# A change to a kernel

A Trainium2 kernel in raw Bass. Each change is traced through the code before it is run; then its result is given, and at the end why.

## The inputs

From the reference program:

~~~python
D_MODEL = 1024
BATCH = 1
SEQ = 256
DEPTH = 4
CHUNK = 64
N_MIXERS = 3
N_LAYERS_A = (DEPTH + 2) // 3
N_LAYERS_B = (DEPTH + 1) // 3
N_LAYERS_C = DEPTH // 3
RMS_EPS = 1e-6
N_MOD = 6
D_FF = -(-8 * D_MODEL // (3 * 256)) * 256
M_D_INNER = 2 * D_MODEL
M_HEAD_DIM = 64
M_HEADS = M_D_INNER // M_HEAD_DIM
M_GROUPS = 8
M_D_STATE = 128
M_D_CONV = 4
M_CONV_DIM = M_D_INNER + 2 * M_GROUPS * M_D_STATE
M_D_IN_PROJ = M_D_INNER + M_CONV_DIM + M_HEADS
R_HEAD_DIM = 64
R_HEADS = D_MODEL // R_HEAD_DIM
R_DECAY_LORA = max(32, int(round(1.8 * D_MODEL ** 0.5 / 32)) * 32)
R_AAA_LORA = max(32, int(round(1.8 * D_MODEL ** 0.5 / 32)) * 32)
R_GATE_LORA = max(32, int(round(0.6 * D_MODEL ** 0.8 / 32)) * 32)
R_GN_EPS = 64e-5
F_HEAD_DIM = 64
F_HEADS = D_MODEL // F_HEAD_DIM
Q_BLOCK = 128
kernel_name = 'hybrid_ssd_rwkv7_fox_adaln_trunk'
~~~

The reference program's inputs, by name, type and shape:

~~~text
x: float32 [1, 256, 1024]
c: float32 [1, 1024]
ada_w: float32 [4, 1024, 6144]
ada_b: float32 [4, 6144]
norm1_w: float32 [4, 1024]
norm2_w: float32 [4, 1024]
ffn_w1: float32 [4, 1024, 2816]
ffn_w3: float32 [4, 1024, 2816]
ffn_w2: float32 [4, 2816, 1024]
m_in_w: float32 [2, 1024, 6176]
m_conv_w: float32 [2, 4, 4096]
m_conv_b: float32 [2, 4096]
m_dt_bias: float32 [2, 32]
m_A_log: float32 [2, 32]
m_D: float32 [2, 32]
m_norm_w: float32 [2, 2048]
m_out_w: float32 [2, 2048, 1024]
r_mix: float32 [1, 6, 1024]
r_w_rkv: float32 [1, 3, 1024, 1024]
r_w0: float32 [1, 1024]
r_w1: float32 [1, 1024, 64]
r_w2: float32 [1, 64, 1024]
r_a0: float32 [1, 1024]
r_a1: float32 [1, 1024, 64]
r_a2: float32 [1, 64, 1024]
r_g1: float32 [1, 1024, 160]
r_g2: float32 [1, 160, 1024]
r_k_k: float32 [1, 1024]
r_k_a: float32 [1, 1024]
r_r_k: float32 [1, 16, 64]
r_lnx_w: float32 [1, 1024]
r_lnx_b: float32 [1, 1024]
r_out_w: float32 [1, 1024, 1024]
f_qkvf_w: float32 [1, 1024, 3088]
f_fgate_b: float32 [1, 16]
f_q_norm_w: float32 [1, 64]
f_k_norm_w: float32 [1, 64]
f_out_w: float32 [1, 1024, 1024]
~~~

## The kernel

This version passes the check below. Parts that the changes do not touch are left out, as marked.

~~~python
from contextlib import ExitStack
import math
import numpy as np
import concourse.bass as bass
from concourse import mybir
ALU = mybir.AluOpType
ACT = mybir.ActivationFunctionType
AX = mybir.AxisListType
F32 = mybir.dt.float32
F32R = mybir.dt.float32r
P = 128
D = 1024
S = 256
DEPTH = 4
KD = D // P
TT = S // P
NB = 512
DFF = 2816
KF = DFF // P
M_IN = 2048
M_KT = M_IN // P
# ... lines 22 to 36 left out
UNITS = 5
# ... lines 38 to 47 left out
NVEC = _at
NVT = -(-NVEC // P)
N_ROWS = 9
VEC_LAYOUT = {"c": "a d -> (a d)", "norm1_w": "a d -> (a d)", "norm2_w": "a d -> (a d)", "m_conv_w": "a b d -> (a b d)",
              "m_conv_b": "a d -> (a d)", "m_norm_w": "a d -> (a d)", "r_mix": "a b d -> (a b d)", "r_r_k": "a b d -> (a b d)"}
for _n in ("r_w0", "r_a0", "r_k_k", "r_k_a", "r_lnx_w", "r_lnx_b"):
    VEC_LAYOUT[_n] = "a d -> (a d)"
def vector_parts():
    out = []
    for name, n in VECTORS:
        r = 0
        while r < n:
            at = COL[name] + r
            m = min(n - r, P - at % P)
            out.append((name, r, m, at % P, at // P))
            r += m
    return out
def trunk(nc, t, out):
    with ExitStack() as ctx:
        def sb(name, shape):
            return ctx.enter_context(nc.sbuf_tensor(name, shape, F32))
        def sem(name):
            return ctx.enter_context(nc.semaphore(name))
        base = -(-nc.sbuf_base // 32) * 32
# ... lines 72 to 74 left out
        assert nc.sbuf_base == base + 4 * (ARENA + KD * S)
        def part(name, off, *shape):
            return nc.alloc_sbuf_tensor_at(name, [P, *shape], F32R, offset=base + 4 * off)
        x = sb("x", [P, TT, D])
        ring = sb("ring", [P, RING, SLOT])
        gate = sb("gate", [P, 2, D])
        vcol = sb("vcol", [P, NVEC])
        mcol = sb("mcol", [P, 32])
        nsc = sb("nsc", [P, 2, KD])
        ident = sb("ident", [P, P])
# ... lines 85 to 87 left out
        after = sb("after", [P, P])
# ... lines 89 to 93 left out
        small = sb("small", [P, 8])
        epsc = sb("epsc", [P, 3])
        dskip = sb("dskip", [P, 2, M_KT])
        qkw = sb("qkw", [P, 2])
        rowb = sb("rowb", [P, 160])
        pend = sb("pend", [P, KD, NC])
        w_hi = ctx.enter_context(nc.sbuf_tensor("w_hi", [P, UNITS, UNIT], F32R))
        w_lo = ctx.enter_context(nc.sbuf_tensor("w_lo", [P, UNITS, UNIT], F32R))
# ... lines 102 to 105 left out
        g_hi = part("g_hi", 2048, KF, S)
        g_lo = part("g_lo", 7680, KF, S)
# ... lines 108 to 111 left out
        psum_acc = [ctx.enter_context(nc.psum_tensor(f"psum_acc{i}", [P, NB], F32)) for i in range(4)]
        psum_act = [ctx.enter_context(nc.psum_tensor(f"psum_act{i}", [P, NB], F32)) for i in range(2)]
        psum_dve = [ctx.enter_context(nc.psum_tensor(f"psum_dve{i}", [P, NB], F32)) for i in range(2)]
# ... lines 115 to 125 left out
        vrow = carve(8192, NVT, P)
        xn = carve(0, TT, D)
        gx = carve(13312, 3, NB)
# ... lines 129 to 136 left out
        zs = carve(15360, 2, NB)
# ... lines 138 to 140 left out
        fv = carve(4096, TT, D)
        fsq = carve(8192, 2, NB)
        frs = carve(9216, 2, NB)
# ... lines 144 to 163 left out
        r_hgS = sb("r_hgS", [P, 2, S])
        act_full, act_free = sem("act_bank_full"), sem("act_bank_free")
        dve_full, dve_free = sem("dve_bank_full"), sem("dve_bank_free")
        acc_full, acc_free = sem("acc_full"), sem("acc_free")
        act_step, dve_step, pool_step = sem("act_step"), sem("dve_step"), sem("pool_step")
        landed = [sem(f"slot_landed{i}") for i in range(RING)]
# ... lines 170 to 175 stand in the diff
        consts, vec_landed, x_landed, row_landed = sem("consts"), sem("vectors_landed"), sem("x_landed"), sem("rows_landed")
        cond_ready, mod_ready = sem("cond_ready"), sem("mod_ready")
        x_ready, rstd_ready, xn_ready = sem("x_ready"), sem("rstd_ready"), sem("xn_ready")
        wdt_landed = sem("narrow_weight_landed")
        dt_raw, dt_e, dt_done = sem("dt_raw"), sem("dt_e"), sem("dt_done")
        xbc_silu, seg_ready, decay_ready, gmat_ready = sem("xbc_silu"), sem("seg_ready"), sem("decay_ready"), sem("gmat_ready")
        z_ready, yz_ready, sq_ready, rs_ready, yn_ready = (sem("z_ready"), sem("yz_ready"), sem("sq_ready"),
                                                          sem("rs_ready"), sem("yn_ready"))
        yn_done = sem("yn_done")
        f_sq, f_rs, f_qk = sem("fox_sq"), sem("fox_rs"), sem("fox_qk_ready")
        f_max, f_exp, f_norm = sem("fox_max"), sem("fox_exp"), sem("fox_norm")
        xs_ready = sem("rwkv_xs_ready")
        r_v2a, r_a2v = sem("rwkv_dve_to_act"), sem("rwkv_act_to_dve")
        r_v2p, r_a2p, ns_ready = sem("rwkv_dve_to_pe"), sem("rwkv_act_to_pe"), sem("rwkv_ns_ready")
        out_landed = sem("out_landed")
# ... lines 191 to 204 left out
        def load_ada(l, i):
            m, k = divmod(i, 4)
            add(("ada", l, i), (slice(0, SLOT), t["ada_w"][l][256 * k:256 * k + 256, m * D:(m + 1) * D].rearrange(
                "(k p) n -> p k n", p=P), P, D))
        def load_cols(how, key, w, n0):
            how(key, (slice(0, SLOT), rows(w, n0, 256), P, 256))
        def load_down(how, key, w, i):
            how((*key, i), (slice(0, SLOT), w[256 * i:256 * i + 256, :].rearrange("(k p) n -> p k n", p=P), P, D))
        def load_ffn(l):
            pending = list(range(NADA)) if l + 1 < DEPTH else []
            for i in range(KF // 2):
                for m, w in enumerate(("ffn_w1", "ffn_w3")):
# ... lines 217 to 225 left out
        for l in range(DEPTH):
# ... lines 227 to 238 left out
            elif l % 3 == 1:
                add(("lora",), (slice(0, 512), rows(t["r_w1"][0], 0, LORA), P, LORA),
                    (slice(512, 1024), rows(t["r_a1"][0], 0, LORA), P, LORA),
                    (slice(1024, 2048), t["r_w2"][0], (0, 64), 0),
                    (slice(1024, 2048), t["r_a2"][0], (64, 128), 0))
                add(("g1",), (slice(0, 1280), rows(t["r_g1"][0], 0, LORA_G), P, LORA_G))
# ... lines 245 to 247 left out
                add(("g2",), (slice(0, 1024), t["r_g2"][0, 0:128], (0, 128), 0),
                    (slice(1024, 2048), t["r_g2"][0, 128:160], (0, 32), 0))
# ... lines 250 to 265 left out
        for n, parts in enumerate(loads):
            total[n % RING] += 16 * len(parts)
            arrive_at.append(total[n % RING])
        n_vec_dmas = len(vector_parts())
# ... lines 270 to 277 left out
        def _(pe):
# ... lines 279 to 308 left out
            def next_unit():
                u = count["unit"]
                count["unit"] += 1
                pe.wait_ge(split_ready, u + 1)
# ... lines 313 to 319 left out
            def down(key, nk, lhs, ready=None, splits=True):
                d = count["down"]
                count["down"] += 1
                if d:
                    pe.wait_ge(acc_free, 4 * d)
# ... lines 325 to 379 left out
            def columns(pieces):
# ... lines 381 to 385 left out
            def modulation_a(l):
                pe.wait_ge(ada_used, NADA * l + 8)
                columns((0, 1))
            def modulation_b(l):
                pe.wait_ge(ada_used, NADA * (l + 1))
                for m in (2, 5):
                    for nh in range(2):
                        b = open_bank("dve")
                        close_bank("dve", mm(b[:, :], ones[:, :], ada[:, m * D + nh * NB:m * D + (nh + 1) * NB]))
                columns((3, 4))
            norms = [0]
            def norm(l, which):
                note(("norm", l, which))
                for j in range(4):
                    who = ("act", "dve")[j % 2]
                    b = open_bank(who)
                    for u in range(2):
                        for tt in range(TT):
                            if j == 0 and u == 0:
                                pe.wait_ge(xn_ready, 2 * norms[0] + tt + 1)
# ... lines 406 to 411 left out
                else:
                    count["split norms"] = count.get("split norms", 0) + 1
                    pe.wait_ge(h_split, 4 * count["split norms"])
            def ffn(l):
# ... lines 416 to 419 left out
                down(("down2", l), KF, lambda k, tt: (g_hi[:, k, tt * P:(tt + 1) * P], g_lo[:, k, tt * P:(tt + 1) * P]),
                     lambda k: pe.wait_ge(g_split, KF // 2 * l + k // 2 + 1))
# ... lines 422 to 527 left out
            def rwkv():
# ... lines 529 to 596 left out
                for B in range(4):
                    def gram(q, lh, rh):
                        pr = slice(64 * q, 64 * q + 64)
                        b = open_bank("dve")
                        for i in range(2):
                            for tt in range(TT):
                                ts = slice(tt * P, (tt + 1) * P)
# ... lines 604 to 657 left out
                for c in range(NC):
                    tt, par = c // 2, c % 2
                    pr = slice(64 * par, 64 * par + 64)
                    cs = slice(c * CH, (c + 1) * CH)
                    if c:
                        read_out("dve", jobs["dve"])
                    for q in range(2):
                        qr = slice(64 * q, 64 * q + 64)
# ... lines 666 to 670 left out
                    for q in range(2):
                        qr = slice(64 * q, 64 * q + 64)
# ... lines 673 to 698 left out
                for j in range(4):
                    b = open_bank("dve")
                    close_bank("dve", mm(b[:, :], halves[:, :], arena[:, 12288 + NB * j:12288 + NB * (j + 1)]))
                for j in range(4):
                    pe.wait_ge(r_a2p, 4 + j + 1)
                    b = open_bank("act")
                    close_bank("act", mm(b[:, :], halves[:, :], arena[:, NB * j:NB * (j + 1)]))
                n = arrive(pe, ("g2",))
                for j in range(4):
                    b = open_bank("dve")
                    for u in range(2):
                        cc = slice((2 * j + u) * P, (2 * j + u + 1) * P)
                        mm(b[:, u * S:(u + 1) * S], slot(n)[:, 0:1024][:, cc], r_hgS[:, 0, :], True, False)
                        last = mm(b[:, u * S:(u + 1) * S], slot(n)[0:32, 1024:2048][:, cc], r_hgS[0:32, 1, :], False, True)
                    close_bank("dve", last)
# ... lines 714 to 728 stand in the diff
                    rwkv()
                else:
                    fox()
                if l == 0:
                    modulation_b(0)
                norm(l, 1)
# ... lines 735 to 750 stand in the diff
            def give(ins):
                job[0] += 1
                ins.then_inc(dve_free, 1)
                dve.wait_ge(dve_free, job[0])
            def flat(v):
                return v.rearrange("p a b -> p (a b)")
            def col(name, i, n=1):
                return vcol[:, COL[name] + i:COL[name] + i + n]
            def wide(name, i, n=KD):
                return col(name, i, n).unsqueeze(2).broadcast_to([P, n, S])
            def adaln(l, i):
                n = arrive(dve, ("ada", l, i))
                m, k4 = divmod(i, 4)
                if i == 0 or i == 8:
# ... lines 765 to 775 stand in the diff
                            dve.wait_ge(dve_step, counts["dve_step"] - (1 - k if hf == 0 else 1))
                release[n] = (ada_used, NADA * l + i + 1)
            at = {"load": 0, "unit": 0}
            keys = list(key_of)
            def stream(until):
                if not rwkv_done[0]:
                    until = min(until, before_rwkv)
                while at["load"] < len(loads):
                    n = at["load"]
                    if n in unit_of:
                        while at["unit"] < unit_of[n] + 2:
                            u = at["unit"]
                            if u >= until:
                                return
                            dve.wait_ge(hi_ready, u + 1)
                            raw = unit_view(n, u - unit_of[n])
                            o = w_lo[:, u % UNITS, :]
# ... lines 793 to 799 stand in the diff
                        if u_next(n) > until:
                            return
                        adaln(*keys[n][1:])
                    at["load"] += 1
            def u_next(n):
                while n < len(loads) and n not in unit_of:
# ... lines 806 to 808 left out
            def modulation_a(l):
                b = take()
                give(V.tensor_copy(mcol[:, 0:16], b[:, 0:16]))
                tell(V.scalar_tensor_tensor(out=nsc[:, 0, :], in0=mcol[:, 8:16], scalar=1.0,
                                            in1=col("norm1_w", l * KD, KD), op0=ALU.add, op1=ALU.mult), mod_ready)
            def modulation_b(l):
                for g in range(2):
                    for nh in range(2):
                        b = take()
                        give(V.tensor_scalar(gate[:, g, nh * NB:(nh + 1) * NB], b[:, :], 1.0, None, ALU.add))
                b = take()
                give(V.tensor_copy(mcol[:, 16:32], b[:, 0:16]))
                tell(V.scalar_tensor_tensor(out=nsc[:, 1, :], in0=mcol[:, 24:32], scalar=1.0,
                                            in1=col("norm2_w", l * KD, KD), op0=ALU.add, op1=ALU.mult), mod_ready)
            norms = [0]
            split_norms = [0]
# ... lines 825 to 832 stand in the diff
                        b = take()
                        for u in range(2):
                            k = 2 * j + u
                            ins = V.tensor_scalar(hT[:, k, :], b[:, u * S:(u + 1) * S], nsc[:, which, k:k + 1],
                                                  mcol[:, 16 * which + k:16 * which + k + 1], ALU.mult, ALU.add)
                            give(ins) if u else tell(ins)
                        if splits:
                            tell(V.tensor_copy(flat(h_hi2[which][:, 2 * j:2 * j + 2, :]), flat(hT[:, 2 * j:2 * j + 2, :])))
                    elif splits:
                        dve.wait_ge(h_hi_ready, 2 * split_norms[0] + j // 2 + 1)
                    if splits:
                        v = slice(2 * j, 2 * j + 2)
                        tell(V.tensor_tensor(flat(h_lo[:, v, :]), flat(hT[:, v, :]), flat(h_hi2[which][:, v, :]).bitcast(F32), ALU.subtract), h_split)
                if splits:
                    split_norms[0] += 1
            def split_narrow(i, width):
                dve.wait_ge(wdt_landed, 16 * i)
                tell(V.tensor_copy(wn_hi[:, :, 0:width], wnar[:, :, 0:width]))
                tell(V.tensor_tensor(wn_lo[:, :, 0:width], wnar[:, :, 0:width], wn_hi[:, :, 0:width].bitcast(F32), ALU.subtract), wn_split)
            res = [0]
            def residual(g):
                for tt in range(TT):
                    for nh in range(2):
                        b = psum_acc[2 * tt + nh]
                        dve.wait_ge(acc_full, 4 * res[0] + 2 * tt + nh + 1)
                        tell(V.tensor_tensor(b[:, :], b[:, :], gate[:, g, nh * NB:(nh + 1) * NB], ALU.mult))
                        xs = x[:, tt, nh * NB:(nh + 1) * NB]
                        tell(V.tensor_tensor(xs, xs, b[:, :], ALU.add), acc_free)
                res[0] += 1
            def ffn(l):
                f0 = first_unit("up", l, 0, 0)
# ... lines 864 to 870 stand in the diff
                    b = take()
                    dve.wait_ge(act_free, mark[("ffn", l)][0] + i + 1)
                    give(V.tensor_tensor(gx[:, i % 3, :], gx[:, i % 3, :], b[:, :], ALU.mult))
                    if i:
                        low(i - 1)
                low(KF // 2 - 1)
                stream(first_unit("down2", l, 0) + KF + UNITS - 1)
                residual(1)
            def mamba(o):
# ... lines 880 to 885 stand in the diff
                for j in range(16):
                    stream(f0 + 2 * j + UNITS)
                    b = take()
                    for tap in range(4):
                        sft = 3 - (3 - tap)
                        for u in range(2):
                            c = 2 * j + u
                            w = col("m_conv_w", o * 128 + (3 - tap) * 32 + c)
                            if tap == 0:
                                ins = V.tensor_scalar(xbcT[:, c, :], b[:, u * S:(u + 1) * S], w, col("m_conv_b", o * 32 + c),
                                                      ALU.mult, ALU.add)
                            else:
                                ins = V.scalar_tensor_tensor(out=xbcT[:, c, sft:S], in0=b[:, u * S:(u + 1) * S - sft], scalar=w,
                                                             in1=xbcT[:, c, sft:S], op0=ALU.mult, op1=ALU.add)
                            give(ins) if (tap == 3 and u == 1) else tell(ins)
                dve.wait_ge(dt_e, o + 1 if o == 0 else 3)
                tell(V.scalar_tensor_tensor(out=dtv[:, 3], in0=dtv[:, 0], scalar=0.0, in1=dtv[:, 2], op0=ALU.max, op1=ALU.add))
                tell(V.scalar_tensor_tensor(out=dtv[:, 4], in0=dtv[:, 3], scalar=-1.0,
                                            in1=rowb[:, 64 + o * 32:96 + o * 32].unsqueeze(1).broadcast_to([P, TT, M_H]),
                                            op0=ALU.mult, op1=ALU.mult))
                for j in range(8):
                    b = take()
                    for tt in range(TT):
                        ins = V.tensor_tensor(xd[:, tt, 256 * j:256 * j + 256].rearrange("p (h d) -> p h d", h=4),
                                              b[:, tt * 256:(tt + 1) * 256].rearrange("p (h d) -> p h d", h=4),
                                              dtv[:, 3, tt, 4 * j:4 * j + 4].unsqueeze(2).broadcast_to([P, 4, HD]), ALU.mult)
                        give(ins) if tt else tell(ins)
# ... lines 913 to 916 left out
                def seg(h):
                    for tt in range(TT):
                        tell(V.tensor_scalar(segw[:, h % 2, tt, :], after[:, :], dtv[:, 4, tt, h:h + 1], None, ALU.mult),
                             seg_ready if tt else dve_step)
                def pair_out(p):
                    b = take()
                    give(V.scalar_tensor_tensor(out=xbcT[:, p, :], in0=xbcT[:, p, :], scalar=dskip[:, o, p:p + 1],
# ... lines 924 to 935 left out
                for g in range(M_G):
                    stream(f0 + 32 + 2 * g + UNITS)
                    dve.wait_ge(act_free, mark[("z", o)][0] + g + 1)
                    tell(V.tensor_tensor(flat(xbcT[:, 2 * g:2 * g + 2, :]), flat(xbcT[:, 2 * g:2 * g + 2, :]), zs[:, g % 2, :], ALU.mult), yz_ready)
                for g in range(M_G):
                    dve.wait_ge(rs_ready, M_G * o + g + 1)
                    for u in range(2):
                        c = 2 * g + u
                        tell(V.scalar_tensor_tensor(out=xbcT[:, c, :], in0=xbcT[:, c, :], scalar=col("m_norm_w", o * 16 + c),
                                                    in1=rsm[:, g % 2, :], op0=ALU.mult, op1=ALU.mult), yn_done if u else dve_step)
                    v = slice(2 * g, 2 * g + 2)
                    tell(V.tensor_copy(flat(y_hi[:, v, :]), flat(xbcT[:, v, :])))
                    tell(V.tensor_tensor(flat(y_lo[:, v, :]), flat(xbcT[:, v, :]), flat(y_hi[:, v, :]).bitcast(F32), ALU.subtract), yn_ready)
                stream(first_unit("mout", o, 0) + M_KT + UNITS - 1)
            def fox():
                f0 = first_unit("qkv", 0)
                split_narrow(2, R_H)
                stream(f0 + UNITS)
                b = take()
                give(V.tensor_tensor(ffv[:, 0], b[:, 0:TT * R_H].rearrange("p (t h) -> p t h", t=TT),
                                     rowb[:, 128:144].unsqueeze(1).broadcast_to([P, TT, R_H]), ALU.add))
                dve.wait_ge(dt_e, 2)
                tell(V.scalar_tensor_tensor(out=ffv[:, 3], in0=ffv[:, 0], scalar=0.0, in1=ffv[:, 2], op0=ALU.min, op1=ALU.subtract))
                for i in range(8):
                    stream(f0 + 2 * i + 2 + UNITS)
# ... lines 961 to 963 left out
                    tell(V.scalar_tensor_tensor(out=v, in0=v, scalar=qkw[:, m:m + 1], in1=frs[:, i % 2, :], op0=ALU.mult, op1=ALU.mult), f_qk)
                for i in range(4):
                    stream(f0 + 16 + 2 * i + UNITS)
# ... lines 967 to 973 left out
                def normalise(h):
                    dve.wait_ge(f_exp, h + 1)
                    tell(V.reciprocal(fst[:, 3, :, h], fst[:, 2, :, h]))
                    for blk, r in enumerate((slice(0, P), slice(P, 384))):
                        tell(V.tensor_scalar(flg[:, h % 4, r], flg[:, h % 4, r], fst[:, 3, blk, h:h + 1], None, ALU.mult), f_norm if blk else dve_step)
                seg(0)
                seg(1)
                for h in range(R_H + 4):
                    if h < R_H:
# ... lines 983 to 985 left out
                        for blk, r in enumerate((slice(0, P), slice(P, 384))):
                            ins = V.tensor_tensor_reduce(flg[:, h % 4, r], b[:, r], neg[:, r], 1.0, -3e38, ALU.add, ALU.max,
                                                         fst[:, 0, blk, h:h + 1])
                            give(ins) if blk else tell(ins)
# ... lines 990 to 994 left out
                    if h >= 4 and h % 2 == 0:
# ... lines 996 to 998 left out
                        give(V.tensor_tensor(o_lo[:, p, :], b[:, 0:256], o_hi[:, p, :].bitcast(F32), ALU.subtract))
                stream(first_unit("fout", 0) + KD + UNITS - 1)
            def rwkv():
# ... lines 1002 to 1009 left out
                for n, (mi, buf) in enumerate(zip((3, 4, 5, 0, 1, 2), (r_xsA, r_xsB) * 3)):
                    if waits[n]:
                        dve.wait_ge(act_full, waits[n])
                    for k in range(KD):
                        tell(V.scalar_tensor_tensor(out=buf[:, k, :], in0=r_dx[:, k, :], scalar=col("r_mix", mi * KD + k),
                                                    in1=hT[:, k, :], op0=ALU.mult, op1=ALU.add), xs_ready if k == KD - 1 else dve_step)
# ... lines 1016 to 1022 left out
                tell(V.tensor_tensor(r_s[:, :, :], r_dx[:, :, :], r_s[:, :, :], ALU.subtract), r_v2a)
# ... lines 1024 to 1048 left out
                def diag(src, par):
                    pr = slice(64 * par, 64 * par + 64)
                    return src[pr].rearrange("p (i t) d -> p i t d", i=2)[:, :, :, 64 * par:64 * par + 64]
                def ns(B, q, lv, s=ns_ready):
                    tell(V.tensor_tensor(wk[q][1][:, :, :], wk[q][0][:, :, :], level[:, lv, :].unsqueeze(1).broadcast_to([P, 4, P]), ALU.mult), ns_ready)
                eye = ident[:, :].unsqueeze(1).broadcast_to([P, 4, P])
                for B in range(4):
                    for q in range(2):
# ... lines 1057 to 1059 left out
                        for par in range(2):
                            pr = slice(64 * par, 64 * par + 64)
                            ms = upto_c[pr, 64 * par:64 * par + 64].unsqueeze(1).unsqueeze(1).broadcast_to([64, 2, 2, 64])
                            ins = V.tensor_tensor(own(r_Arb, B, q, pr), diag(blocks(b), par), ms, ALU.mult)
                            give(ins) if par else tell(ins)
                        for m, ms in enumerate((before_c, upto_c)):
# ... lines 1066 to 1075 left out
                    for lv in range(1, 6):
                        for q in range(2):
# ... lines 1078 to 1084 left out
                            else:
                                if B == 3 and q == 1:
                                    tell(V.memset(r_S[:, :, :], 0.0))
                                for par in range(2):
                                    pr = slice(64 * par, 64 * par + 64)
                                    ins = V.tensor_tensor(own(r_XT4, B, q, pr), diag(wk[q][3], par), diag(blocks(b), par), ALU.add)
                                    give(ins) if par else tell(ins)
                dve.wait_ge(act_free, mark["chunks"][0])
                for c in range(NC):
                    tt, par = c // 2, c % 2
                    pr = slice(64 * par, 64 * par + 64)
                    cs = slice(c * CH, (c + 1) * CH)
# ... lines 1097 to 1101 left out
                    for q in range(2):
                        b = take()
                        qr = slice(64 * q, 64 * q + 64)
                        give(V.tensor_tensor(r_k[qr, :, cs], r_k[qr, :, cs], heads8(b, qr), ALU.add))
                    b = take()
                    give(V.tensor_tensor(r_k[:, :, cs], r_k[:, :, cs], heads8(b, slice(0, P)), ALU.add))
# ... lines 1108 to 1115 left out
                for j in range(4):
                    dve.wait_ge(r_a2v, 8 + j)
                    v = flat(r_k[:, 2 * j:2 * j + 2, :])
                    tell(V.tensor_tensor(v, v, flat(r_dx[:, 2 * j:2 * j + 2, :]), ALU.mult))
                    for u in range(2):
                        k = 2 * j + u
                        tell(V.tensor_scalar(r_k[:, k, :], r_k[:, k, :], col("r_lnx_w", k), col("r_lnx_b", k), ALU.mult, ALU.add))
# ... lines 1123 to 1137 stand in the diff
                    rwkv()
                    rwkv_done[0] = True
                else:
                    fox()
                if l == 0:
                    modulation_b(0)
                residual(0)
                norm(l, 1)
# ... lines 1146 to 1152 stand in the diff
            counts = {}
            job = [0]
            def tell(ins, s=act_step):
                counts[s.name] = counts.get(s.name, 0) + 1
                ins.then_inc(s, 1)
                act.wait_ge(s, counts[s.name])
# ... lines 1159 to 1161 left out
            def give(ins):
                job[0] += 1
                ins.then_inc(act_free, 1)
                act.wait_ge(act_free, job[0])
            def flat(v):
                return v.rearrange("p a b -> p (a b)")
            def col(name, i):
                return vcol[:, COL[name] + i:COL[name] + i + 1]
# ... lines 1170 to 1172 left out
            def stream(until):
                if not rwkv_done[0]:
                    until = min(until, before_rwkv)
                while at[0] < min(until, n_units[0]):
                    u = at[0]
                    n = split_loads[u // 2]
                    if u % 2 == 0:
                        act.wait_ge(landed[n % RING], arrive_at[n])
                    if u >= UNITS:
                        act.wait_ge(*unit_release[u - UNITS])
                    o = w_hi[:, u % UNITS, :]
                    raw = unit_view(n, u % 2)
                    if len(raw.shape) == 3:
                        o = o.rearrange("p (k c) -> p k c", k=KD)
                    tell(A(o, raw, ACT.Copy), hi_ready)
                    at[0] += 1
            norms = [0]
# ... lines 1190 to 1201 stand in the diff
                    for u in range(2):
                        k = 2 * j + u
                        ins = A(hT[:, k, :], b[:, u * S:(u + 1) * S], ACT.Identity, scale=nsc[:, which, k:k + 1],
                                bias=mcol[:, 16 * which + k:16 * which + k + 1])
                        give(ins) if u else tell(ins)
                    if (l, which) != (1, 0):
                        tell(A(flat(h_hi2[which][:, 2 * j:2 * j + 2, :]), flat(hT[:, 2 * j:2 * j + 2, :]), ACT.Copy), h_hi_ready)
                norms[0] += 1
            def ffn(l):
                f0 = first_unit("up", l, 0, 0)
                def high(i):
                    act.wait_ge(dve_free, mark[("ffn", l)][1] + i + 1)
                    tell(A(flat(g_hi[:, 2 * i:2 * i + 2, :]), gx[:, i % 3, :], ACT.Copy), g_hi_ready)
                for i in range(KF // 2):
                    stream(f0 + 4 * i + UNITS)
                    b = take()
                    if i >= 3:
                        act.wait_ge(g_split, KF // 2 * l + i - 2)
                    give(A(gx[:, i % 3, :], b[:, :], ACT.Silu))
                    stream(f0 + 4 * i + 2 + UNITS)
# ... lines 1222 to 1224 left out
                stream(first_unit("down2", l, 0) + KF + UNITS - 1)
            def log1p_exp(v):
                tell(A(v[:, 1], v[:, 0], ACT.Abs))
                tell(A(v[:, 2], v[:, 1], ACT.Exp, scale=-1.0))
                tell(A(v[:, 2], v[:, 2], ACT.Ln, bias=epsc[:, 2:3]), dt_e)
            def mamba(o):
                f0 = first_unit("xbc", o, 0)
                stream(f0 + UNITS)
# ... lines 1233 to 1239 stand in the diff
                for h in range(M_H):
                    b = take()
                    if h >= 3:
                        act.wait_ge(gmat_ready, M_H * o + h - 2)
                    give(A(dec[:, h % 3, :], b[:, 0:384], ACT.Exp))
                for g in range(M_G + 1):
                    if g < M_G:
                        stream(f0 + 32 + 2 * g + UNITS)
# ... lines 1248 to 1252 left out
                        give(A(zs[:, g % 2, :], b[:, :], ACT.Silu))
                    if g:
                        act.wait_ge(yz_ready, M_G * o + g)
                        tell(A(flat(sqz[:, 2 * g - 2:2 * g, :]), flat(xbcT[:, 2 * g - 2:2 * g, :]), ACT.Square), sq_ready)
                for g in range(M_G):
# ... lines 1258 to 1260 left out
                    give(A(rsm[:, g % 2, :], b[:, 0:256], ACT.Ln, scale=1.0 / 256, bias=epsc[:, 0:1]))
                    tell(A(rsm[:, g % 2, :], rsm[:, g % 2, :], ACT.Exp, scale=-0.5), rs_ready)
                stream(first_unit("mout", o, 0) + M_KT + UNITS - 1)
            def fox():
                f0 = first_unit("qkv", 0)
                stream(f0 + UNITS)
                act.wait_ge(dve_free, mark["fox"][1] + 1)
                log1p_exp(ffv)
                def project(i):
                    b = take()
                    m, j = i // 4, i % 4
                    tell(A(fsq[:, i % 2, :], b[:, :], ACT.Square), f_sq)
                    give(A(flat(fqk[:, m, 2 * j:2 * j + 2, :]), b[:, :], ACT.Copy))
                def inv_rms(i):
# ... lines 1275 to 1277 left out
                    give(A(frs[:, i % 2, :], b[:, :], ACT.Ln, scale=1.0 / HD, bias=epsc[:, 0:1]))
                    tell(A(frs[:, i % 2, :], frs[:, i % 2, :], ACT.Exp, scale=-0.5), f_rs)
                for i in range(8):
                    stream(f0 + 2 * i + UNITS)
                    project(i)
                    stream(f0 + 2 * i + 2 + UNITS)
# ... lines 1284 to 1286 left out
                stream(f0 + 24 + UNITS - 1)
                d0 = mark["foxhead"][1]
                for h in range(R_H + 2):
                    if h < R_H:
                        act.wait_ge(f_max, h + 1)
                        for blk, r in enumerate((slice(0, P), slice(P, 384))):
                            tell(A(flg[:, h % 4, r], flg[:, h % 4, r], ACT.Exp, bias=fst[:, 1, blk, h:h + 1],
                                   accum_out=fst[:, 2, blk, h:h + 1]), f_exp if blk else act_step)
# ... lines 1295 to 1301 left out
                stream(first_unit("fout", 0) + KD + UNITS - 1)
            def rwkv():
# ... lines 1304 to 1310 left out
                for m, (dst, w) in enumerate(((r_s, "r_w0"), (r_a, "r_a0"))):
                    for j in range(4):
                        b = take()
                        for u in range(2):
                            k = 2 * j + u
                            ins = A(dst[:, k, :], b[:, u * S:(u + 1) * S], ACT.Sigmoid, bias=col(w, k))
                            give(ins) if u else tell(ins)
                for dst in (r_r, r_v):
                    for j in range(4):
                        b = take()
                        give(A(flat(dst[:, 2 * j:2 * j + 2, :]), b[:, :], ACT.Copy))
                def tokens(dst):
                    for j in range(4):
                        b = take()
                        give(A(dst[:, :, 256 * j:256 * j + 256], b[:, :].rearrange("p (t d) -> p t d", t=TT), ACT.Copy))
                tokens(r_vt)
                act.wait_ge(r_v2a, 1)
                for j in range(4):
                    tell(A(flat(r_xsB[:, 2 * j:2 * j + 2, :]), flat(r_xsA[:, 2 * j:2 * j + 2, :]), ACT.Square), r_a2p)
                for j in range(4):
                    b = take()
                    ins = A(flat(r_xsB[:, 2 * j:2 * j + 2, :]), b[:, :], ACT.Sqrt)
                    give(ins)
                    tell(A(small[:, 6:7], epsc[:, 2:3], ACT.Copy), r_a2v)
                act.wait_ge(r_v2a, 2)
                tell(A(flat(r_s), flat(r_s), ACT.Exp, scale=-E_HALF), r_a2v)
                act.wait_ge(r_v2a, 3)
                tell(A(flat(r_xsB), flat(r_dx), ACT.Exp, scale=E_HALF), r_a2v)
                tell(A(flat(r_dx), flat(r_dx), ACT.Exp, scale=-E_HALF), r_a2v)
                tokens(r_bt)
                tokens(r_kt)
                for B in range(4):
                    for q in range(2):
# ... lines 1344 to 1347 left out
                        qr = slice(64 * q, 64 * q + 64)
# ... lines 1349 to 1353 left out
                for c in range(NC):
                    pr = slice(64 * (c % 2), 64 * (c % 2) + 64)
# ... lines 1356 to 1358 left out
                for j in range(4):
                    act.wait_ge(dve_free, mark["gn"][1] + j + 1)
                    tell(A(flat(r_dx[:, 2 * j:2 * j + 2, :]), flat(r_k[:, 2 * j:2 * j + 2, :]), ACT.Square), r_a2p)
                for j in range(4):
                    b = take()
# ... lines 1364 to 1377 stand in the diff
                    mamba(l // 3)
                elif l % 3 == 1:
                    rwkv()
                    rwkv_done[0] = True
                else:
# ... lines 1383 to 1386 left out
        def _(pool):
            G = nc.gpsimd
            n = [0]
            def done(ins):
                n[0] += 1
                ins.then_inc(pool_step, 1)
# ... lines 1393 to 1417 stand in the diff
            done(G.memset(upto[:, :], 1.0))
            select(upto[:, 0:256], [[1, 256]], 0, -1)
            select(upto[:, 256:384], [[1, P]], 0, -1)
            done(G.memset(after[:, :], 1.0))
            select(after[:, :], [[-1, P]], -1, 1)
            done(G.memset(neg[:, :], 0.0))
            select(neg[:, 0:P], [[-1, P]], 0, 1, NEG)
            select(neg[:, 256:384], [[-1, P]], 0, 1, NEG)
            done(G.memset(epsc[:, 0:1], EPS))
            done(G.memset(epsc[:, 1:2], R_GN_EPS))
            done(G.memset(epsc[:, 2:3], 1.0))
            for m, dlt in ((before_c, -1), (upto_c, 0)):
                done(G.tensor_copy(m[:, :], halves[:, :]))
                select(m[:, :], [[1, P]], dlt, -1)
            for lv in range(6):
                s = 1 << lv
                done(G.memset(level[:, lv, :], 0.0))
                v = level[:, lv, :].rearrange("p (b r) -> p b r", r=2 * s)[:, :, 0:s]
                done(G.memset(v, 1.0))
                select(v, [[-2 * s, P // (2 * s)], [0, s]], -s, 1)
                select(v, [[2 * s, P // (2 * s)], [0, s]], 2 * s - 1, -1)
            G.memset(small[:, 6:8], 0.0).then_inc(consts, 1)
            for l in range(1, DEPTH):
                pool.wait_ge(acc_free, 8 * l - 4)
                if l == 1:
                    pool.dma_start(wnar[:, :, 0:R_H], t["f_qkvf_w"][0][:, 3 * D:].rearrange("(k p) n -> p k n", p=P)).then_inc(wdt_landed, 16)
                if l == 3:
                    pool.dma_start(wnar[:, :, :], t["m_in_w"][1][:, M_IN + M_XBC:].rearrange("(k p) n -> p k n", p=P)).then_inc(wdt_landed, 16)
                done(G.memset(ada[:, :], 0.0))
                pool.dma_start(ada[0:1, :], t["ada_b"][l:l + 1, :]).then_inc(ada_bias, 16)
        @block.sync
        def _(sp):
            sp.dma_start(x[:, :, :], t["x"][0].rearrange("(t p) d -> p t d", p=P)).then_inc(x_landed, 16)
            for n, parts in enumerate(loads):
                if n >= RING:
                    sp.wait_ge(*release[n - RING])
                for cols, src, who, w in parts:
                    if isinstance(who, tuple):
                        dst = slot(n)[who[0]:who[1], cols]
                    else:
                        dst = slot(n)[:, cols].rearrange("p (k c) -> p k c", c=w)
                    sp.dma_start(dst, src).then_inc(landed[n % RING], 16)
            sp.wait_ge(acc_free, 8 * DEPTH)
            sp.dma_start(out[0].rearrange("(t p) d -> p t d", p=P), x[:, :, :]).then_inc(out_landed, 16)
            sp.wait_ge(out_landed, 16)
_OUTS = [((1, S, D), 'float32')]
def kernel(**inputs):
# ... lines 1465 to 1475 left out
    for i, (shape, dtype) in enumerate(_OUTS):
# ... lines 1477 to 1481 left out
~~~

## The check

Each version is built for the chip and then run in the instruction-level simulator with its race detector on. The run must end, and the outputs must be finite and agree with the reference within bounds. A version can fail by a data race, a semaphore race, a deadlock, NaN or inf, wrong values, a read of memory that it has not written, or a refusal by the build. The simulator fills memory that was never written with NaN and refuses most reads of bytes that still belong to an earlier tile.

## Change 1, to the kernel above

~~~diff
--- before.py
+++ after.py
@@ -170,6 +170,7 @@
         ada_used, unit_used, raw_used = sem("ada_slot_used"), sem("unit_used"), sem("raw_slot_used")
         hi_ready, split_ready = sem("unit_hi_ready"), sem("unit_split_ready")
         h_hi_ready, h_split, g_hi_ready, g_split = sem("h_hi_ready"), sem("h_split"), sem("g_hi_ready"), sem("g_split")
+        ident_ready = sem("identity_ready")
         wn_split = sem("narrow_weight_split")
         ada_zero, ada_bias = sem("ada_zeroed"), sem("ada_bias_landed")
         mixer_done = sem("mixer_done")
@@ -714,15 +715,20 @@
                 freed(("g2",), "dve")
                 j0 = jobs["dve"]
                 down(("rout",), KD, lambda k, tt: r_k[:, k, tt * P:(tt + 1) * P], lambda k: read_out("dve", j0 - 3 + k // 2), False)
-            pe.wait_ge(consts, 1)
+            pe.wait_ge(ident_ready, 1)
             pe.wait_ge(vec_landed, 16 * n_vec_dmas)
             for v in range(NVT):
                 r = min(P, NVEC - v * P)
                 b = open_bank("act")
                 close_bank("act", tr(b[:, 0:r], vrow[0:r, v, :], r))
+            pe.wait_ge(consts, 1)
             modulation_a(0)
             for l in range(DEPTH):
+                if l == 1:
+                    modulation_b(l)
                 norm(l, 0)
+                if l > 1:
+                    modulation_b(l)
                 if l % 3 == 0:
                     mamba(l // 3)
                 elif l % 3 == 1:
@@ -735,16 +741,16 @@
                 ffn(l)
                 if l + 1 < DEPTH:
                     modulation_a(l + 1)
-                    modulation_b(l + 1)
         @block.vector
         def _(dve):
             V = nc.vector
             counts = {}
             job = [0]
-            def tell(ins, s=dve_step):
+            def tell(ins, s=dve_step, hold=True):
                 counts[s.name] = counts.get(s.name, 0) + 1
                 ins.then_inc(s, 1)
-                dve.wait_ge(s, counts[s.name])
+                if hold:
+                    dve.wait_ge(s, counts[s.name])
             def take():
                 dve.wait_ge(dve_full, job[0] + 1)
                 return psum_dve[job[0] % 2]
@@ -765,11 +771,13 @@
                     dve.wait_ge(ada_bias, 16 * (l + 1))
                 for k in range(2):
                     for hf in range(2):
+                        if (k, hf) == (0, 1) and counts.get("ada_slot_used"):
+                            dve.wait_ge(ada_used, counts["ada_slot_used"])
                         o = ada[:, m * D + hf * NB:m * D + (hf + 1) * NB]
                         ins = V.scalar_tensor_tensor(out=o, in0=slot(n)[:, k * D + hf * NB:k * D + (hf + 1) * NB],
                                                      scalar=col("c", 2 * k4 + k), in1=o, op0=ALU.mult, op1=ALU.add)
                         if k == 1 and hf == 1:
-                            tell(ins, ada_used)
+                            tell(ins, ada_used, hold=False)
                         else:
                             counts["dve_step"] = counts.get("dve_step", 0) + 1
                             ins.then_inc(dve_step, 1)
@@ -793,7 +801,7 @@
                             hi = w_hi[:, u % UNITS, :].bitcast(F32)
                             if len(raw.shape) == 3:
                                 o, hi = (v.rearrange("p (k c) -> p k c", k=KD) for v in (o, hi))
-                            tell(V.tensor_tensor(o, raw, hi, ALU.subtract), split_ready)
+                            tell(V.tensor_tensor(o, raw, hi, ALU.subtract), split_ready, hold=False)
                             at["unit"] += 1
                         release[n] = (split_ready, unit_of[n] + 2)
                     elif keys[n][0] == "ada":
@@ -825,8 +833,8 @@
             def norm(l, which):
                 norms[0] += 1
                 splits = (l, which) != (1, 0)
-                dve.wait_ge(rstd_ready, norms[0])
                 for tt in range(TT):
+                    dve.wait_ge(rstd_ready, 2 * norms[0] - 1 + tt)
                     tell(V.tensor_scalar(xn[:, tt, :], x[:, tt, :], small[:, 4 + tt:5 + tt], None, ALU.mult), xn_ready)
                 for j in range(4):
                     if j % 2:
@@ -864,7 +872,7 @@
                 def low(i):
                     v = slice(2 * i, 2 * i + 2)
                     dve.wait_ge(g_hi_ready, KF // 2 * l + i + 1)
-                    tell(V.tensor_tensor(flat(g_lo[:, v, :]), gx[:, i % 3, :], flat(g_hi[:, v, :]).bitcast(F32), ALU.subtract), g_split)
+                    tell(V.tensor_tensor(flat(g_lo[:, v, :]), gx[:, i % 3, :], flat(g_hi[:, v, :]).bitcast(F32), ALU.subtract), g_split, hold=False)
                 stream(f0 + UNITS)
                 for i in range(KF // 2):
                     stream(f0 + 4 * i + 2 + UNITS)
@@ -880,6 +888,8 @@
                 f0 = first_unit("xbc", o, 0)
                 split_narrow(1 if o == 0 else 3, M_H)
                 stream(f0 + UNITS)
+                if o == 0:
+                    dve.wait_ge(consts, 1)
                 b = take()
                 give(V.tensor_tensor(dtv[:, 0], b[:, 0:TT * M_H].rearrange("p (t h) -> p t h", t=TT),
                                      rowb[:, o * 32:o * 32 + 32].unsqueeze(1).broadcast_to([P, TT, M_H]), ALU.add))
@@ -1123,15 +1133,17 @@
                     tell(V.tensor_tensor(v, v, flat(r_v[:, 2 * j:2 * j + 2, :]), ALU.add))
                     b = take()
                     give(V.tensor_tensor(v, v, b[:, :], ALU.mult))
-            dve.wait_ge(cond_ready, 1)
             dve.wait_ge(row_landed, 16 * N_ROWS)
             tell(V.tensor_scalar(qkw[:, 0:1], qkw[:, 0:1], HD ** -0.5, None, ALU.mult))
-            dve.wait_ge(ada_bias, 16)
-            dve.wait_ge(consts, 1)
+            dve.wait_ge(cond_ready, 1)
             stream(0)
             modulation_a(0)
             for l in range(DEPTH):
+                if l == 1:
+                    modulation_b(l)
                 norm(l, 0)
+                if l > 1:
+                    modulation_b(l)
                 if l % 3 == 0:
                     mamba(l // 3)
                 elif l % 3 == 1:
@@ -1146,7 +1158,6 @@
                 ffn(l)
                 if l + 1 < DEPTH:
                     modulation_a(l + 1)
-                    modulation_b(l + 1)
         @block.scalar
         def _(act):
             A = nc.scalar.activation
@@ -1190,12 +1201,15 @@
             def norm(l, which):
                 if norms[0] == 0:
                     act.wait_ge(x_landed, 16)
-                else:
-                    act.wait_ge(acc_free, 4 * norms[0])
                 for tt in range(TT):
-                    tell(A(xn[:, tt, :], x[:, tt, :], ACT.Square, accum_out=small[:, tt:tt + 1]))
-                tell(A(small[:, 2:4], small[:, 0:2], ACT.Ln, scale=1.0 / D, bias=epsc[:, 0:1]))
-                tell(A(small[:, 4:6], small[:, 2:4], ACT.Exp, scale=-0.5), rstd_ready)
+                    for nh in range(2):
+                        if norms[0]:
+                            act.wait_ge(acc_free, 4 * norms[0] - 3 + 2 * tt + nh)
+                        r = slice(nh * NB, (nh + 1) * NB)
+                        tell(A(xn[:, tt, r], x[:, tt, r], ACT.Square, accum_out=small[:, nh:nh + 1]))
+                    tell(A(small[:, 2:3], small[:, 0:1], ACT.Identity, bias=small[:, 1:2]))
+                    tell(A(small[:, 3:4], small[:, 2:3], ACT.Ln, scale=1.0 / D, bias=epsc[:, 0:1]))
+                    tell(A(small[:, 4 + tt:5 + tt], small[:, 3:4], ACT.Exp, scale=-0.5), rstd_ready)
                 act.wait_ge(mod_ready, 1 if norms[0] == 0 else 2 * l + 2)
                 for j in (0, 2):
                     b = take()
@@ -1233,7 +1247,7 @@
                 act.wait_ge(dve_free, mark[("mamba", o)][1] + 1)
                 log1p_exp(dtv)
                 for j in range(16):
-                    stream(f0 + 2 * j + UNITS)
+                    stream(f0 + 2 * j + 2 + UNITS)
                     act.wait_ge(dve_free, mark[("conv", o)][1] + j + 1)
                     v = flat(xbcT[:, 2 * j:2 * j + 2, :])
                     tell(A(v, v, ACT.Silu), xbc_silu)
@@ -1364,14 +1378,27 @@
                     v = flat(r_dx[:, 2 * j:2 * j + 2, :])
                     give(A(v, b[:, :], ACT.Ln, scale=1.0 / HD, bias=epsc[:, 1:2]))
                     tell(A(v, v, ACT.Exp, scale=-0.5), r_a2v)
+            for name, r, m, p0, tile in vector_parts():
+                src = t[name].rearrange(VEC_LAYOUT[name]).rearrange("(r p) -> r p", p=P)
+                act.dma_start(vrow[p0:p0 + m, tile, :], src[r:r + m, :]).then_inc(vec_landed, 16)
+            for i, (dst, src) in enumerate((
+                    (rowb[:, 0:64], t["m_dt_bias"].rearrange("a h -> (a h)").partition_broadcast(P)),
+                    (rowb[:, 64:128], t["m_A_log"].rearrange("a h -> (a h)").partition_broadcast(P)),
+                    (rowb[:, 128:144], t["f_fgate_b"].rearrange("a h -> (a h)").partition_broadcast(P)),
+                    (qkw[0:64, 0:1], t["f_q_norm_w"].rearrange("a h -> h a")), (qkw[64:128, 0:1], t["f_q_norm_w"].rearrange("a h -> h a")),
+                    (qkw[0:64, 1:2], t["f_k_norm_w"].rearrange("a h -> h a")), (qkw[64:128, 1:2], t["f_k_norm_w"].rearrange("a h -> h a")),
+                    (dskip[0:64, :, :].rearrange("p a b -> p (a b)"), t["m_D"].rearrange("a (c two) -> two (a c)", two=2)[0].partition_broadcast(64)),
+                    (dskip[64:128, :, :].rearrange("p a b -> p (a b)"), t["m_D"].rearrange("a (c two) -> two (a c)", two=2)[1].partition_broadcast(64)))):
+                with nc.allow_non_contiguous_dma(reason="a few columns"):
+                    act.dma_start(dst, src).then_inc(row_landed, 16)
             for v in range(NVT):
                 b = take()
                 r = min(P, NVEC - v * P)
                 give(A(vcol[:, v * P:v * P + r], b[:, 0:r], ACT.Copy))
-            act.wait_ge(consts, 1)
+            tell(A(vcol[:, 0:KD], vcol[:, 0:KD], ACT.Silu), cond_ready)
             act.wait_ge(row_landed, 16 * N_ROWS)
             tell(A(rowb[:, 64:128], rowb[:, 64:128], ACT.Exp))
-            tell(A(vcol[:, 0:KD], vcol[:, 0:KD], ACT.Silu), cond_ready)
+            act.wait_ge(consts, 1)
             for l in range(DEPTH):
                 norm(l, 0)
                 if l % 3 == 0:
@@ -1393,25 +1420,13 @@
                 pool.wait_ge(pool_step, n[0])
             def select(v, pattern, base, mult, fill=0.0, op=ALU.is_ge):
                 done(G.affine_select(out=v, in_=v, compare_op=op, fill=fill, base=base, pattern=pattern, channel_multiplier=mult))
-            for name, r, m, p0, tile in vector_parts():
-                src = t[name].rearrange(VEC_LAYOUT[name]).rearrange("(r p) -> r p", p=P)
-                pool.dma_start(vrow[p0:p0 + m, tile, :], src[r:r + m, :]).then_inc(vec_landed, 16)
-            for i, (dst, src) in enumerate((
-                    (rowb[:, 0:64], t["m_dt_bias"].rearrange("a h -> (a h)").partition_broadcast(P)),
-                    (rowb[:, 64:128], t["m_A_log"].rearrange("a h -> (a h)").partition_broadcast(P)),
-                    (rowb[:, 128:144], t["f_fgate_b"].rearrange("a h -> (a h)").partition_broadcast(P)),
-                    (qkw[0:64, 0:1], t["f_q_norm_w"].rearrange("a h -> h a")), (qkw[64:128, 0:1], t["f_q_norm_w"].rearrange("a h -> h a")),
-                    (qkw[0:64, 1:2], t["f_k_norm_w"].rearrange("a h -> h a")), (qkw[64:128, 1:2], t["f_k_norm_w"].rearrange("a h -> h a")),
-                    (dskip[0:64, :, :].rearrange("p a b -> p (a b)"), t["m_D"].rearrange("a (c two) -> two (a c)", two=2)[0].partition_broadcast(64)),
-                    (dskip[64:128, :, :].rearrange("p a b -> p (a b)"), t["m_D"].rearrange("a (c two) -> two (a c)", two=2)[1].partition_broadcast(64)))):
-                with nc.allow_non_contiguous_dma(reason="a few columns"):
-                    pool.dma_start(dst, src).then_inc(row_landed, 16)
+            done(G.memset(ident[:, :], 0.0))
+            G.affine_select(out=ident[:, :], in_=ident[:, :], compare_op=ALU.not_equal, fill=1.0, base=0,
+                            pattern=[[-1, P]], channel_multiplier=1).then_inc(ident_ready, 1)
             done(G.memset(ada[:, :], 0.0))
             pool.dma_start(ada[0:1, :], t["ada_b"][0:1, :]).then_inc(ada_bias, 16)
             pool.dma_start(wnar[:, :, :], t["m_in_w"][0][:, M_IN + M_XBC:].rearrange("(k p) n -> p k n", p=P)).then_inc(wdt_landed, 16)
             done(G.memset(ones[:, :], 1.0))
-            done(G.memset(ident[:, :], 0.0))
-            select(ident[:, :], [[-1, P]], 0, 1, 1.0, ALU.not_equal)
             done(G.memset(halves[:, :], 0.0))
             done(G.memset(halves[0:64, 0:64], 1.0))
             done(G.memset(halves[64:128, 64:128], 1.0))
~~~

### Trace

**1. Hunks in order, no judgement.**
- Semaphores: adds `ident_ready`.
- PE prologue: transposes wait `ident_ready` instead of `consts`; `consts` is waited before `modulation_a(0)`.
- PE loop: `modulation_b(l)` leaves the end of layer l-1. It stands before `norm(l, 0)` for l=1 and after it for l>1.
- DVE `tell`: gains `hold`.
- DVE `adaln`: last op uses `hold=False`; a wait on `ada_used` is added at (k, hf) = (0, 1).
- DVE `stream`: `split_ready` with `hold=False`.
- DVE `norm`: `rstd_ready` is waited per tt.
- DVE `ffn.low`: `g_split` with `hold=False`.
- DVE `mamba`: waits `consts` when o=0.
- DVE prologue: drops the `ada_bias` and `consts` waits; `modulation_b` moves as on PE.
- ACT `norm`: squares by halves, uses columns `small[:, 0:4]`, and increments `rstd_ready` twice.
- ACT `mamba`: streams two units further.
- ACT prologue: takes the vector and row DMAs; `cond_ready` comes earlier.
- Pool: loses those DMAs; builds `ident` first.

**2. Identity and the vector transposes.** Is `ident` complete when PE reads it? Pool runs `done(G.memset(ident...))`, which waits for `pool_step`, then the `affine_select` that itself increments `ident_ready`. PE waits for 1, plus `vec_landed` 16·n_vec_dmas. The increment sits on the producing instruction, so the read is ordered. `ones`, used by `mm(b[:, :], ones[:, :], ...)`, comes after PE's `consts` wait.

**3. Moved DMAs.** The issuing queue becomes ACT, an HWDGE issuer. Destinations are `vrow`, `rowb`, `qkw` and `dskip` in SBUF, with no cast or accumulate. Full totals are waited on: `vec_landed` by PE, `row_landed` at 16·N_ROWS by ACT and DVE. ACT issues them before its first `take`, so PE's wait can be met.

**4. Removed DVE prologue waits.** `adaln` keeps `dve.wait_ge(ada_bias, 16 * (l + 1))`, reached for `i == 0 or i == 8`, so the zeroed and biased `ada` is covered. `col("c", ...)` is covered by `cond_ready`, incremented by the Silu that follows every `vcol` copy. `rowb` columns 0:64 are covered by `row_landed`. The exponential on `rowb[:, 64:128]` now follows `cond_ready`. Its DVE reader in `mamba` comes after `dt_e`, which ACT raises later in its own order, each step having been waited for. Covered.

**5. `hold=False` in `adaln`.** Trip i ends with an unheld write of half 1. Trip i+1 starts with (0, 0), half 0, whose last writer (1, 0) was waited for by `counts["dve_step"] - 0`. Then (0, 1) waits on `ada_used` at its current count, so the half-1 read-after-write is ordered. The first trip has no count and needs none. PE readers wait on `ada_used` directly.

**6. `hold=False` on `split_ready` and `g_split`.** PE waits `split_ready >= u + 1`, and ring release uses `(split_ready, unit_of[n] + 2)`; both name completed increments. For `g_lo`, PE waits `g_split`. ACT rewrites `gx[:, i % 3]` only after `g_split >= i - 2`, and at i=3 that is 1, the completion of `low(0)`. These reads stay protected.

**7. Squares by halves.** With norms[0]=1 the acc_free waits are 1, 2, 3, 4 for (tt, nh) = (0,0), (0,1), (1,0), (1,1). `residual` increments in that order after each `x` add. For norms[0]=7 they are 25 to 28. DVE waits `rstd_ready` at 1, 2 on its first norm and 15, 16 on its eighth, against two increments per norm. `xn[:, 0]` is written by DVE while ACT writes `xn[:, 1]`; these are disjoint. Could ACT write `xn` while PE still finishes the down matmuls of later banks? FFN operands start at arena word 2048, past `xn` at 0 to 2048. The placements of `y_hi` and `o_hi` are left out, so nothing is concluded for those.

**8. ACT's longer stream in `mamba`.** At j=0 it converts through f0+6, which needs unit f0+1 freed by PE's pair j=0, whose hi and lo pieces were made by `stream(f0 + UNITS)`. At j=15 unit f0+36 needs f0+31. DVE's j=15 call reaches f0+35, so PE can consume f0+31. No unit cycle shows; PE's exact frees are left out.

**9. `mod_ready` counts against the moved `modulation_b`.** ACT's unchanged line is `act.wait_ge(mod_ready, 1 if norms[0] == 0 else 2 * l + 2)`. Each modulation half raises `mod_ready` by one, on DVE.
- a(0): 1; norm(0,0) needs 1.
- b(0): 2; norm(0,1) needs 2.
- a(1): 3, then b(1) before the norm: 4; norm(1,0) needs 4, met. norm(1,1) needs 4, met.
- a(2): 5, at the end of layer 1. norm(2,0) needs 2·2+2 = 6.

The sixth increment is in `modulation_b(2)`, which DVE now runs after its `norm(2, 0)`.

**10. Can DVE finish norm(2,0) without ACT?** There `splits = (l, which) != (1, 0)` is True. DVE writes both `xn` tiles, since ACT's `rstd_ready` increments precede its `mod_ready` wait. At j=0 it takes the `elif splits` branch: `dve.wait_ge(h_hi_ready, 2 * split_norms[0] + j // 2 + 1)`. Split norms so far are (0,0), (0,1) and (1,1), so the target is 7. ACT has given two per split norm, 6 in all. The seventh comes from ACT's j=0 `tell(..., h_hi_ready)`, which lies behind its wait for `mod_ready >= 6`. ACT therefore waits for DVE's `modulation_b(2)`, and DVE waits for ACT's seventh `h_hi_ready` before reaching it. PE cannot help, because neither semaphore is incremented there.

**11. Is some other increment of `mod_ready` possible?** Printed increments are only the two `tell(..., mod_ready)` calls. The passing count, two per layer, fits exactly 2l+2 with both halves done before the norm. Layer 1 escapes because its half was placed before the norm.

**12. Weighing.** The cycle at the first norm of layer 2 holds on every schedule. The earlier changes closed on printed lines, except the unseen operand placements in step 7, which give only a possible earlier race. The expected failure is that ACT and DVE stop for ever at norm(2,0).

Verdict before the run: it deadlocks (chance of passing: 3 in 100).

### Result

The version deadlocked.

~~~text
DeadlockException: Deadlock detected!
simulate(): machine quiescent with 6 timeline(s) still parked — deadlock:
  Core 0: DVE waits for ACT, ACT waits for DVE.
  Core 0: DVE is stuck at I-15874 (TensorTensor, kernel.py:853): h_hi_ready (Sem117) is 6 and must be >= 7. ACT I-19764 (Activation, kernel.py:1222) would add 1, but comes 3 instructions after I-19759, where ACT is stuck; 7 more instructions would add to it.
  Core 0: ACT is stuck at I-19759 (EventSemaphore, just before kernel.py:1218): mod_ready (Sem131) is 5 and must be >= 6. DVE I-15912 (TensorScalarPtr, kernel.py:829) would add 1, but comes 23 instructions after I-15874, where DVE is stuck; 2 more instructions would add to it.
  Core 0: PE is stuck at I-6842 (EventSemaphore, just before kernel.py:300): h_split (Sem118) is 12 and must be >= 16. DVE I-15874 (TensorTensor, kernel.py:853) would add 1, but DVE is stuck at it; 15 more instructions would add to it.
  Core 0: SP is stuck at I-21845 (DMACopy, kernel.py:1474): unit_split_ready (Sem116) is 200 and must be >= 202. DVE I-15920 (TensorTensor, kernel.py:804) would add 1, but comes 28 instructions after I-15874, where DVE is stuck; 223 more instructions would add to it.
  Core 0: PL is stuck at I-21448 (DMACopy, kernel.py:1460): acc_free (Sem105) is 16 and must be >= 20. DVE I-16400 (TensorTensor, kernel.py:868) would add 1, but comes 321 instructions after I-15874, where DVE is stuck; 15 more instructions would add to it.
~~~

## Trying a fix

Steps 9 and 10 found this cycle: mod_ready is 5, ACT demands 6; h_hi_ready is 6, DVE demands 7. The a half supplies norm(l, 0), the b half norm(l, 1), so the ACT target must be 2 * l + 1 + which; that also corrects norm(3, 0).

~~~diff
--- before.py
+++ after.py
@@ -1211,5 +1211,5 @@
                     tell(A(small[:, 3:4], small[:, 2:3], ACT.Ln, scale=1.0 / D, bias=epsc[:, 0:1]))
                     tell(A(small[:, 4 + tt:5 + tt], small[:, 3:4], ACT.Exp, scale=-0.5), rstd_ready)
-                act.wait_ge(mod_ready, 1 if norms[0] == 0 else 2 * l + 2)
+                act.wait_ge(mod_ready, 2 * l + 1 + which)
                 for j in (0, 2):
                     b = take()
~~~

Norm(2, 0) then needs 5 and norm(3, 0) needs 7, both supplied by modulation_a, while the second norms still need 6 and 8. The first norms read only nsc row 0 and mcol columns 0 to 7, which modulation_b leaves alone. The open risk is a race hidden so far in layers 2 or 3, chiefly o_hi against the earlier squares into xn, whose placement is unseen. Passing is likely. Chance of passing: 84 in 100.

The patched version passed the check.

The run confirms that a target of `2 * l + 1 + which` ends the cycle in layer 2 and that no like stop follows in layer 3; the patched version was not run on a chip. This is a cure that gives up no part of the change. Norm(1, 0) now asks for 3 instead of 4, the count that `modulation_a(1)` completes. The race that the forecast feared from the unseen `o_hi` placement did not show in the simulator.

## Why change 1 failed

The deciding rule comes from the code: each engine goes through its own stream in order, only DVE's two modulation halves increment `mod_ready`, and only ACT's norm increments `h_hi_ready` in the printed lines. Before the change, both halves for l > 0 ran ahead of `norm(l, 0)`, so `2 * l + 2` was already reached there. A chip would hang too; unsatisfiable semaphore waits are the first kernel-level cause in the Trainium skill's page on debugging hangs (not run).

The trace in hindsight. The verdict before the run was right, and steps 9 and 10 decided it. One slip is in step 8: "DVE's j=15 call reaches f0+35". `if u >= until: return` makes the bound exclusive, so that call ends at unit f0+34, which still covers f0+31. Step 8 also leans on left-out PE frees, and step 7 leaves the `y_hi` and `o_hi` placements open. The deadlock itself settles neither; the patched version keeps both edits and met no such fault in the simulator.

To carry over. When a block that increments a counted semaphore moves past a consumer, recompute every threshold on that semaphore for each layer, and check whether the block now sits behind a wait that the consumer itself must satisfy.
